# A change to a kernel

A Trainium2 kernel in Tile. Each change is traced through the code before it is run; then its result is given, and at the end why.

## The inputs

From the reference program:

~~~python
D_MODEL = 1024
BATCH = 1
SEQ = 512
DEPTH = 1
GRID_W = 64
CTX_LEN = 256
RET_HEADS = 4
RET_DK = 128
RET_DV = 128
RET_CHUNK = 128
GLA_HEADS = 4
GLA_DK = 64
GLA_DV = 128
GLA_RANK = 16
GLA_TAU = 16.0
GLA_CHUNK = 64
RET_WIDTH = RET_HEADS * RET_DV
GLA_WIDTH = GLA_HEADS * GLA_DV
D_MIX = RET_WIDTH + GLA_WIDTH
D_FF = 2816
N_MOD = 9
ROPE_BASE = 10000.0
EPS = 1e-6
IN_WIDTHS = (RET_HEADS * RET_DK, RET_HEADS * RET_DK, RET_WIDTH, RET_WIDTH,
             GLA_HEADS * GLA_DK, GLA_HEADS * GLA_DK, GLA_WIDTH, GLA_WIDTH, GLA_RANK, GLA_RANK)
IN_COLS = sum(IN_WIDTHS)
IN_SPLITS = tuple(int(v) for v in np.cumsum(IN_WIDTHS)[:-1])
N_ATTN_HEADS = 8
HEAD_DIM = 64
ATTN_WIDTH = N_ATTN_HEADS * HEAD_DIM
N_RG_BLOCKS = 8
RG_WIDTH = 512
RG_BLOCK = RG_WIDTH // N_RG_BLOCKS
MIX_WIDTH = ATTN_WIDTH + RG_WIDTH
IN_COLS_2 = 3 * ATTN_WIDTH + 2 * RG_WIDTH
DILATED_PATTERNS = ((128, 1), (512, 4), (2048, 16))
BAND_BLOCK = 64
ROPE_THETA = 10000.0
CONV_WIDTH = 4
RG_C = 8.0
def setup_inputs(seed=0):
    out = dict(first_inputs(seed))
    for name, value in second_inputs(seed + 1).items():
        if name != "x":
            out[name + "_2"] = value
    return out
def setup_inputs(seed=0):
    import zlib
    import numpy as np
    out = dict(_drawn_inputs(seed))
    spreads = {}
    factors = {'norm1_w': 5.843,
     'ret_norm_w': 6.61,
     'gla_norm_w': 6.976,
     'norm3_w': 6.271,
     'rg_a_b_2': 8.0,
     'rg_x_b_2': 8.0,
     'norm_cross_g_2': 8.0,
     'norm_mem_g_2': 6.988,
     'norm_mlp_g_2': 5.491}
    for name, (base, spread) in spreads.items():
        noise = np.random.default_rng([zlib.crc32(name.encode()), seed]).standard_normal(out[name].shape)
        drawn = base * np.exp(spread * noise) if base else spread * noise
        out[name] = jnp.asarray(drawn.astype(out[name].dtype))
    for name, factor in factors.items():
        out[name] = (out[name] * factor).astype(out[name].dtype)
    return out
~~~

## The kernel

This version passes the check below. Parts that the changes do not touch are left out, as marked.

~~~python
import math
from contextlib import ExitStack
import numpy as np
import concourse.bass as bass
import concourse.tile as tile
from concourse import mybir
from concourse.masks import make_identity
from concourse._compat import with_exitstack
F32 = mybir.dt.float32
F32R = mybir.dt.float32r
I32 = mybir.dt.int32
U8 = mybir.dt.uint8
AF = mybir.ActivationFunctionType
ALU = mybir.AluOpType
P = 128
D = 1024
NK = D // P
NL = 512
NC = 256
DFF = 2816
NF = DFF // P
DFF2 = 4096
EPS = 1e-6
FFN1_GROUPS = (6, 6, 5, 5)
FFN2_GROUPS = (8, 7, 7)
# ... lines 26 to 31 stand in the diff
FIRST = 7
MOST = {"as": 2, "at": 2, "gl": 2, "gs": 2, "gx": 2, "rs": 2, "cs": 2, "ctp": 2, "rgr": 2, "rgi": 2}
LEVELS = (1, 2, 4, 8, 16, 32)
VEC = {}
_n = 0
for _name, _w in (
    ("norm1_w", 8), ("norm2_w", 8), ("norm3_w", 8), ("final_norm_w", 8),
# ... lines 39 to 46 left out
class View:
# ... lines 48 to 53 left out
    def __getitem__(self, key):
        return self._with(lambda ap: ap[key], self._probe()[key])
# ... lines 56 to 65 left out
    def bitcast(self, dtype):
        return self._with(lambda ap: ap.bitcast(dtype), self._probe())
# ... lines 68 to 72 left out
class Planned(View):
    STRETCH = 256
    def __init__(self, make, key, dtype, shape):
        n = max(1, shape[1] // self.STRETCH) if len(shape) == 2 and key[0] != "pp" else 1
        super().__init__(self, (), tuple(shape), tuple(range(n)))
        self.make, self.key, self.dtype, self.got = make, key, dtype, None
        self.keys = (key,)
        self.writer, self.readers = [None] * n, [[] for _ in range(n)]
        self.first = self.last = None
        self.left = 0
    def __getitem__(self, key):
        v = super().__getitem__(key)
        if len(self.parts) > 1 and isinstance(key, tuple) and len(key) == 2 and isinstance(key[1], slice):
            at = range(self.shape[1])[key[1]]
# ... lines 87 to 93 left out
class Engine:
    def __init__(self, plan, name, engine):
        self._plan, self._name, self._engine = plan, name, engine
    def __getattr__(self, method):
        def call(*args, **kwargs):
            self._plan.add(self._name, self._engine, method, args, kwargs)
        return call
TABLES = {
    AF.Exp: (0, 6), AF.Tanh: (0, 2, 8, 10, 11, 18), AF.Sigmoid: (2,), AF.Silu: (18,), AF.Sin: (9, 18),
    AF.Sqrt: (3,), AF.Ln: (5, 6), AF.Gelu_apprx_tanh: (11,),
}
class Plan:
    HOP = 130
    HOPS = {("PE", "ACT"): 190, ("PE", "DVE"): 190, ("DVE", "PE"): 250, ("ACT", "PE"): 250}
    CHAIN = 130
# ... lines 109 to 116 stand in the diff
        self.caps[(pool.name, tag)] = bufs - spare
        t = Planned(lambda: pool.tile(shape, dtype, tag=tag, name=name, bufs=bufs), (pool.name, tag), dtype, shape)
        if most:
            t.keys += (("kind", kind),)
            self.caps[t.keys[1]] = most
        return t
    def add(self, name, engine, method, args, kwargs):
        outs = [args[0]] + ([kwargs["accum_out"]] if "accum_out" in kwargs else [])
        outs = [x for x in outs if isinstance(x, View)]
        ins = [x for x in list(args[1:]) + [v for k, v in kwargs.items() if k != "accum_out"] if isinstance(x, View)]
        i = len(self.ops)
        deps = set()
        for x in ins:
            deps.update(x.tile.writer[p] for p in x.parts)
        for x in outs:
            for p in x.parts:
                deps.add(x.tile.writer[p])
                deps.update(x.tile.readers[p])
        for x in ins:
            for p in x.parts:
                x.tile.readers[p].append(i)
# ... lines 138 to 140 left out
        deps.discard(None)
        deps.discard(i)
        tiles = {x.tile for x in ins + outs}
        for t in tiles:
            t.left += 1
            t.last = i
            if t.first is None:
                t.first = i
        func = None
# ... lines 150 to 156 stand in the diff
        if name == "PE":
            n = cols(args[0])
            rhs = args[2] if method == "matmul" else args[1]
            if method == "matmul" and rhs.tile.dtype == F32R and n >= 256:
                self.warm = True
                return 0.422 * n
            part = 1 if args[0].shape[0] != 64 else 0.75 if n == 64 else 0.53
# ... lines 164 to 170 stand in the diff
        if name == "ACT":
            return 93 + 0.833 * n + 93 * sum(isinstance(kwargs.get(k), View) for k in ("bias", "scale", "accum_out"))
        if name == "POOL":
            return 150 + 2.1 * n
        if method == "reciprocal":
            return 60 + 6.3 * n
        if method == "tensor_tensor_reduce":
            return 330 + 1.04 * n
        pointers = sum(isinstance(x, View) and x.shape == (128, 1) for x in args[1:])
        fast = method in ("tensor_copy", "tensor_scalar", "memset") and not any(x.tile.key[0] == "pp" for x in ins)
        return 66 + (0.53 if fast else 1.04) * n + 60 * pointers
    def issue(self):
        ops, n = self.ops, len(self.ops)
        waiting = [len(o[5]) for o in ops]
        after = [[] for _ in ops]
        for i, o in enumerate(ops):
            for d in o[5]:
                after[d].append(i)
        ready = [0.0] * n
        load = {}
        for key, cap in self.caps.items():
            load[key] = np.zeros(n + 1, np.int32)
        seen = set()
        for o in ops:
            for t in o[6]:
                if t not in seen:
                    seen.add(t)
                    for key in t.keys:
                        load[key][t.first : t.last + 1] += 1
        for key, v in load.items():
            assert v.max() <= self.caps[key], f"{key}: {v.max()} tiles at once for {self.caps[key]} places"
        free = {key: [0.0] * cap for key, cap in self.caps.items()}
        engines = sorted({o[0] for o in ops})
        avail = {e: [] for e in engines}
        for i in range(n):
            if waiting[i] == 0:
                avail[ops[i][0]].append(i)
# ... lines 208 to 214 left out
        def allowed(i):
            when = 0.0
            need = {}
            for t in ops[i][6]:
                if t not in ahead:
                    for key in t.keys:
                        k, first = need.get(key, (0, 0))
                        need[key] = k + 1, max(first, t.first)
            for key, (k, first) in need.items():
                if len(free[key]) < k:
                    return None
                if first > oldest and load[key][oldest:first].max() + k > self.caps[key]:
                    return None
                when = max(when, sorted(free[key])[k - 1])
            return when
        def pick(e):
            t0, choice = None, None
            cand = []
            for i in avail[e]:
                if i > oldest + self.WINDOW:
                    continue
                w = allowed(i)
                if w is not None:
                    cand.append((max(ready[i], w, clock[e]), i))
            if not cand:
                return None
            first = min(c[0] for c in cand)
# ... lines 242 to 247 stand in the diff
            if e == "ACT":
                stay = [c for c in now if ops[c[1]][8] is None or table in ops[c[1]][8]]
                old = min(now, key=lambda c: c[1])
                if stay and not (first - ready[old[1]] > self.PATIENCE):
                    now = stay
            c = min(now, key=lambda c: c[1])
            return c
        while oldest < n:
            for e in list(stale):
                best[e] = pick(e)
# ... lines 258 to 270 stand in the diff
            start[i] = t0
            stale.add(e)
            for t in tiles:
                begins = t not in ahead
                if begins:
                    for key in t.keys:
                        free[key].remove(min(free[key]))
                        if t.first > oldest:
                            load[key][oldest : t.first] += 1
                    ahead[t] = oldest
                left[t] -= 1
                if left[t] == 0:
                    for key in t.keys:
                        free[key].append(landed + self.HOP)
                        load[key][max(oldest, ahead[t]) : t.last + 1] -= 1
                    stale.update(engines)
                elif begins:
                    stale.update(engines)
            for j in after[i]:
                waiting[j] -= 1
                same = ops[j][0] == e
                hop = (0 if e in ("SP", "PE") else self.CHAIN) if same else self.HOPS.get((e, ops[j][0]), self.HOP)
                ready[j] = max(ready[j], landed + hop)
                if waiting[j] == 0:
                    avail[ops[j][0]].append(j)
                    stale.add(ops[j][0])
# ... lines 297 to 302 left out
        for i in order:
            name, engine, method, args, kwargs, _, tiles = ops[i][:7]
            begun = {t.key for t in tiles if t.got is None}
            args = [x.real() if isinstance(x, View) else x for x in args]
            kwargs = {k: x.real() if isinstance(x, View) else x for k, x in kwargs.items()}
            ins = getattr(engine, method)(*args, **kwargs).ins
            behind = {previous[key].name for key in (name, *begun) if key in previous}
# ... lines 310 to 316 left out
def tile_two_blocks(ctx: ExitStack, tc: tile.TileContext, a: dict, out: bass.AP, dbg=None):
    nc = tc.nc
    dbg = dbg or {}
    plan = Plan(tc)
    V, S_, G, T = (plan.engine(x, y) for x, y in (("DVE", nc.vector), ("ACT", nc.scalar), ("POOL", nc.gpsimd), ("PE", nc.tensor)))
    sync = plan.engine("SP", nc.sync)
    cp = ctx.enter_context(tc.tile_pool(name="cp", bufs=1))
    wp = ctx.enter_context(tc.tile_pool(name="wp", bufs=2))
    sp = ctx.enter_context(tc.tile_pool(name="sp", bufs=SLOTS))
    tp = ctx.enter_context(tc.tile_pool(name="tp", bufs=2))
    pp = ctx.enter_context(tc.tile_pool(name="pp", bufs=8, space=bass.MemoryType.PSUM))
    counter = [0]
    def fresh(base):
        counter[0] += 1
        return f"{base}_{counter[0]}"
    def slot(base="s"):
        return plan.tile(sp, [P, 512], F32, "s", fresh(base), SLOTS)
    def slotr(base="r"):
        return plan.tile(sp, [P, 512], F32R, "s", fresh(base), SLOTS)
# ... lines 336 to 339 left out
    def bank(base="p"):
        return plan.tile(pp, [P, 512], F32, "ps", fresh(base), 8, 0, base, MOST.get(base, 0))
    def wide4(base="w4"):
        return plan.tile(tp, [P, 1024], F32, "w4", fresh(base), 4)
    def small(cols, base="c", dt=F32):
        return plan.tile(cp, [P, cols], dt, fresh("t_" + base), fresh(base), 1)
# ... lines 346 to 348 left out
    ident = small(P, "ident")
    make_identity(nc, ident.handle())
    wide = small(P, "wide")
    V.memset(wide, 1.0)
    ones = wide[:, :1]
    vec = small(NVEC, "vec")
    sync.dma_start(vec, a["vecs"])
# ... lines 356 to 365 stand in the diff
        lo = plan.tile(wp, [P, 1024], F32R, "wl", fresh("wl"), WBUFS)
        split(hi[:, :cols], lo[:, :cols], raw[:, :cols], by)
        return hi, lo
    def split(dst_hi, dst_lo, src, by=V):
        S_.activation(dst_hi, src, AF.Copy)
        by.tensor_tensor(dst_lo, src, dst_hi.bitcast(F32), op=ALU.subtract)
    def product(dst, x, y, start=True, stop=True):
        T.matmul(dst, x[0], y[0], start=start, stop=False)
        T.matmul(dst, x[0], y[1], start=False, stop=False)
        T.matmul(dst, x[1], y[0], start=False, stop=stop)
    def gemm(outs, lhs, rhs):
        n = len(lhs)
        for k in range(n):
            for s, o in enumerate(outs):
                T.matmul(o, lhs[k][0], rhs[s][k][0], start=(k == 0), stop=False)
                T.matmul(o, lhs[k][0], rhs[s][k][1], start=False, stop=False)
        for k in range(n):
            for s, o in enumerate(outs):
                T.matmul(o, lhs[k][1], rhs[s][k][0], start=False, stop=(k == n - 1))
# ... lines 385 to 388 left out
    def wspare(ap, width=P):
        raw, parts = wraw(ap, 1024), []
        for i in range(2):
            two = slotr("sh"), slotr("sl")
            split(*two, raw[:, 512 * i : 512 * i + 512])
            parts += wcols(two, 512 // width, width)
        return parts
    def sumsq(parts, add=True, base="ss", by=V):
        n = parts[0][0].shape[-1]
        terms = []
        for i, (x, sc) in enumerate(parts):
            q = slot(base)[:, :n]
            S_.activation(q, x, AF.Square, scale=sc)
            if add and terms and i + 1 < len(parts):
                by.tensor_tensor(terms[0], terms[0], q, op=ALU.add)
            else:
                terms.append(q)
        return terms
    def colsum(terms, dst):
        n = terms[0].shape[-1] // P
        for t in range(n):
            for i, q in enumerate(terms):
                T.matmul(dst[:, t : t + 1], q[:, t * P : (t + 1) * P], ones, start=(i == 0), stop=(i == len(terms) - 1))
# ... lines 412 to 427 stand in the diff
            T.matmul(dst[:, t * P : (t + 1) * P], y[:, t : t + 1].to_broadcast([P, P]), ident, start=True, stop=True)
    def rstd(views, by=V):
        n = views[0].shape[-1]
# ... lines 431 to 436 stand in the diff
        spread(rstd(views, by), n // P, rb)
        return rb[:, :n]
    def factors(y, *scales):
        rb = bank("rb")
        spread(y, 4, rb)
        made = [slot("fac") for _ in scales]
        for t, sc in zip(made, scales):
            S_.activation(t, rb, AF.Copy, scale=sc)
        return made
    class Stream:
        def __init__(self, n, x):
            self.n, self.x, self.h = n, x, None
        def room(self):
            if self.n == 512:
                self.h = [(slotr("hh"), slotr("hl")) for _ in range(NK)]
            else:
                two = [slotr("h2") for _ in range(NK)]
                self.h = [(t[:, :NC], t[:, NC:]) for t in two]
# ... lines 455 to 458 left out
    def fill(st, a, b, rb, gain, shift):
        for k in range(NK):
            h = slot("h")[:, : b - a]
            V.scalar_tensor_tensor(h, st.x[k][:, a:b], gain(k), rb, op0=ALU.mult, op1=ALU.mult)
# ... lines 463 to 465 left out
    def renorm(gain, shift):
        def f(span):
# ... lines 468 to 470 left out
            fill(st, a, b, rms_rstd([x[:, a:b] for x in st.x]), gain(st), shift(st))
        return f
    def carry(gain):
        def f(o):
            if o == 0:
                lat.room()
            hi, lo = lat.h[o]
            S_.activation(hi, lat.x[o], AF.Copy, scale=gain(o))
            V.scalar_tensor_tensor(lo, lat.x[o], gain(o), hi.bitcast(F32), op0=ALU.mult, op1=ALU.subtract)
# ... lines 480 to 482 left out
    def gemm_span(lhs, span, pairs):
        st, a, b = span
        po = bank()[:, : b - a]
        gemm([po], lhs, [cutp(pairs, a, b)])
        return po
    def project(lhs, pairs_of, update, streams, after=None, each=None):
        whole = [(st, 0, st.n) for st in streams]
        for o in range(NK if after is None else NK - TAIL):
            ps = [bank()[:, : st.n] for st in streams]
# ... lines 492 to 503 left out
    def spans_of(streams):
        lat = streams[0]
        return [(lat, 0, 256), (lat, 256, 512), *((st, 0, st.n) for st in streams[1:])]
    def load(n, name, ap):
        per = 512 // n
        t = [slot(name) for _ in range(NK // per)]
        for k, x in enumerate(t):
            sync.dma_start(x, ap[:, per * k : per * k + per])
        return Stream(n, [t[k // per][:, (k % per) * n : (k % per + 1) * n] for k in range(NK)])
    mod = [[[small(1, "mod") for _ in range(NK)] for _ in range(2)] for c in range(2)]
    mod += [[small(NK, "mod") for _ in range(2 if c < 5 else 1)] for c in range(2, 9)]
# ... lines 515 to 527 stand in the diff
        t = small(8, "gain")
        V.tensor_scalar(t, mod[c][s], 1.0, None, op0=ALU.add)
        V.tensor_mul(t, t, col(name, 0, 8))
        return lambda k: t[:, k : k + 1]
    def shift_of(c, s):
        return lambda k: mod[c][s][:, k : k + 1]
    def half_gate(c, s):
        t = small(8, "gate")
        V.tensor_scalar(t, mod[c][s], 0.5, None, op0=ALU.mult)
        return lambda k: t[:, k : k + 1]
    dp = ctx.enter_context(tc.tile_pool(name="dp", bufs=1, space=bass.MemoryType.DRAM))
    md = plan.tile(dp, [P, 4, NL], F32, "md", "md", 1)
    def memory():
        mem.room()
        for k in range(NK):
            hi, lo = mem.h[k]
            gain = col("norm_mem_g_2", k)
            S_.activation(hi, mem.x[k], AF.Copy, scale=gain)
            V.scalar_tensor_tensor(lo, mem.x[k], gain, hi.bitcast(F32), op0=ALU.mult, op1=ALU.subtract)
        ck2 = [slot("ck") for _ in range(2)]
        for u in range(4):
# ... lines 549 to 555 stand in the diff
            V.tensor_mul(ck2[u // 2][:, (u % 2) * NC : (u % 2 + 1) * NC], po, memf[:, :NC])
            yield
        cv = [slot("cv") for _ in range(2)]
        for u in range(2):
            w = wspare(a["w_cv"][u][:, :1024], 256) + wspare(a["w_cv"][u][:, 1024:], 256)
            for m in range(2):
                po = bank()[:, :256]
                tok_major(w, mem.h, m, po)
                S_.activation(cv[m][:, u * 256 : (u + 1) * 256], po, AF.Copy, scale=y[:, m : m + 1])
# ... lines 565 to 573 stand in the diff
        for k in range(NK):
            gain, b = small(1, "gain"), mod[0][s][k]
            ada_first(1, s, k, junk)
            V.scalar_tensor_tensor(gain, mod[1][s][k], 1.0, col("norm1_w", k), op0=ALU.add, op1=ALU.mult)
            ada_first(0, s, k, junk)
            x = slot("xn")[:, : st.n]
            V.tensor_mul(x, st.x[k], rb)
            hi, lo = st.h[k]
            S_.activation(hi, x, AF.Identity, scale=gain, bias=b)
            S_.activation(x, x, AF.Identity, scale=gain, bias=b)
            V.tensor_sub(lo, x, hi.bitcast(F32))
            yield
    def conditions(s):
        t = wide4("cond")
# ... lines 588 to 601 stand in the diff
            T.matmul(sums[i], ups[i][k][0], lat.h[k][0], start=(k == 0), stop=False)
            T.matmul(sums[i], ups[i][k][0], lat.h[k][1], start=False, stop=False)
            T.matmul(sums[i], ups[i][k][1], lat.h[k][0], start=False, stop=(k == NK - 1))
    for k in range(NK):
        next(normal)
        for i in range(len(ups)):
            begin(i, k)
        for i in range(len(ups), min(FIRST, k + 2)):
# ... lines 610 to 619 stand in the diff
            if st not in made:
                made[st] = f(0 if st is lat else 1)
            return made[st]
        return get
    def log1p_exp_neg(x, cols):
        t = [small(cols, "l1p") for _ in range(6)]
        xa, n, r, e, z, s = t
        V.tensor_scalar(xa, x, -1.0, None, op0=ALU.mult)
        V.tensor_tensor(xa, xa, x, op=ALU.min)
        V.tensor_scalar(xa, xa, -87.0, None, op0=ALU.max)
        big = 12582912.0
        V.tensor_scalar(n, xa, 1.4426950408889634, big, op0=ALU.mult, op1=ALU.add)
# ... lines 632 to 638 left out
        V.tensor_scalar(n, n, 127.0, 8388608.0, op0=ALU.add, op1=ALU.mult)
        bits = small(cols, "bits", I32)
        V.tensor_copy(bits, n)
        V.tensor_mul(e, e, bits.bitcast(F32))
        V.tensor_scalar(z, e, 2.0, None, op0=ALU.add)
# ... lines 644 to 650 left out
        V.scalar_tensor_tensor(s, z, 2.0, s, op0=ALU.mult, op1=ALU.mult)
        return s
    def swiglu(streams, up, down, groups, gate, side=None, after=None, each=None, begun=(), ahead=0):
        f0, first = 0, ahead
        for g, F in enumerate(groups):
            hid = {st: [] for st in streams}
            def finish(span, t, hi, lo, p1, p3):
                _, x, y = span
# ... lines 659 to 661 left out
            def some(f, part):
                act = {st: slot("act") for st in part}
                for st in part:
                    if st.n == 512:
                        hid[st].append((slotr("hi"), slotr("lo")))
                    else:
                        t2 = slotr("hid")
                        hid[st].append((t2[:, :NC], t2[:, NC:]))
# ... lines 670 to 672 left out
                if g == 0 and f < LEAD and not first:
# ... lines 674 to 678 left out
                for j, w in enumerate(ws):
                    if not ps[j]:
                        ps[j] = [bank()[:, : st.n] for st in part]
# ... lines 682 to 685 left out
            for f in range(f0, f0 + F):
                some(f, streams[:1] if f < first else streams)
                if f == first - 1:
                    for e in range(first):
                        some(e, streams[1:])
                if side is not None:
                    side(f)
            def update(span, o, po):
                st, x, y = span
                V.scalar_tensor_tensor(st.x[o][:, x:y], po, gate(st)(o), st.x[o][:, x:y], op0=ALU.mult, op1=ALU.add)
# ... lines 696 to 709 stand in the diff
           renorm(per_stream(lambda s: gain_of("norm2_w", 4, s)), per_stream(lambda s: shift_of(3, s))), begun=sums, ahead=ALONE)
    for k in range(NK):
        dump(f"x1_{k}", lat.x[k])
        dump(f"c1_{k}", ctx_.x[k])
    hl_, hc_ = lat.h, ctx_.h
    xd = plan.tile(dp, [P, NK, NL], F32, "xd", "xd", 1)
    for k in range(NK):
        sync.dma_start(xd[:, k], xt[k])
    dec = small(8, "dec")
# ... lines 719 to 724 left out
    def fm(ap, with_ctx, evac):
        w = wcols(wload(ap))
        ps = [bank()] + ([bank()[:, :NC]] if with_ctx else [])
        if leading[0] > 0:
            leading[0] -= 1
            two = [ps[0], bank()]
            for i, span in enumerate(((0, 256), (256, 512))):
                gemm([two[i][:, :256]], w, [cutp(lat.h, *span)])
                evac(slice(*span), two[i][:, :256])
            if with_ctx:
                gemm([ps[1]], w, [ctx_.h])
                evac(None, ps[1])
            return
        gemm(ps, w, [lat.h] + ([ctx_.h] if with_ctx else []))
# ... lines 739 to 741 left out
    def keep(dst, scale=1.0, dst_c=None):
        def f(sl, po):
            if sl is None:
                S_.activation(dst_c, po, AF.Copy)
            else:
                S_.activation(dst[:, sl], po, AF.Copy, scale=scale)
        return f
    def times(dst, factor):
        return lambda sl, po: V.tensor_mul(dst[:, sl], po, factor[:, sl])
# ... lines 751 to 753 left out
    fm(a["w_rank"], True, keep(rank_l, 1.0, rank_c[:, :NC]))
# ... lines 755 to 758 left out
    onec = small(8, "onec")
    V.memset(onec, 1.0)
    lvl = plan.tile(sp, [P, 2048], U8, "s", "lvl", SLOTS)
    lvl = [lvl[:, i * NC : (i + 1) * NC] for i in range(len(LEVELS))]
# ... lines 763 to 767 left out
    gq = [slot("gq") for _ in range(2)]
    gk = [slot("gk") for _ in range(2)]
    gkc2 = slot("gkc")
    gkc = [gkc2[:, i * NC : (i + 1) * NC] for i in range(2)]
# ... lines 772 to 774 left out
    def log_gate(zdir, ft, h, n, c):
        base = 32 * zdir
        pz = bank("pz")[:, :n]
        T.matmul(pz, gw[base : base + 16, ft * P : (ft + 1) * P], h[base : base + 16, :n], start=True, stop=True)
        b = col("gla_gate_b_b" if zdir else "gla_gate_b_f", ft)
        e = slot("ge")[:, :n]
        S_.activation(e, pz, AF.Abs, bias=b)
        S_.activation(e, e, AF.Exp, scale=-1.0)
        S_.activation(e, e, AF.Ln, bias=1.0)
        g = slot("gg")[:, :n]
        V.tensor_scalar(g, pz, b, 0.0, op0=ALU.add, op1=ALU.min)
# ... lines 786 to 791 left out
    cum_l = [[log_gate(z, ft, rank_l, NL, slot("gc")) for z in range(2)] for ft in range(2)]
    cum_c = []
    for ft in range(2):
        c2 = slot("gcc")
        cum_c.append([log_gate(z, ft, rank_c, NC, c2[:, z * NC : (z + 1) * NC]) for z in range(2)])
    def value_units(ap, dst):
        for u in range(2):
            w = wwide(ap[u])
            for t in range(6):
                po = bank()[:, :256]
# ... lines 802 to 805 left out
                S_.activation(dst[t][:, u * 256 : (u + 1) * 256], po, AF.Copy)
    def value_pairs(ap):
        w, made = wwide(ap), []
        for t in range(6):
            po, two = bank()[:, :256], slotr("gv")
# ... lines 811 to 814 left out
            made.append((two[:, :256], two[:, 256:]))
            split(*made[-1], po)
        return made
    zmul = [None] * 8
    stat = plan.tile(cp, [P, 32], F32, "mstat", "mstat", 1)
    i16 = 1.0 / 16.0
    def head_out(h, o_ps, kind):
        sq = slot("osq")
        S_.activation(sq, o_ps, AF.Square)
        o = slot("o")
        S_.activation(o, o_ps, AF.Copy)
        zmul[h] = o
        return sq
    def head_stats(h, sq):
        st = bank("ost")
# ... lines 830 to 832 left out
    for ft in range(2):
# ... lines 834 to 837 left out
        fa = plan.tile(tp, [P, 6, 8], F32, "fa", fresh("fa"), 2)
        A128Q, A128K, A256Q, A256K, AXQF, AXQB = range(6)
        fc = plan.tile(tp, [P, 2, 4], F32, "fc", fresh("fc"), 2)
# ... lines 841 to 849 left out
        def scan(dst, src):
            n = src.shape[-1]
            V.tensor_tensor_scan(dst, onec[:, :n], src, 0.0, ALU.mult, ALU.add)
# ... lines 853 to 860 left out
        S_.activation(fa, fa, AF.Exp, scale=i16)
        S_.activation(fc, fc, AF.Exp, scale=i16)
        def c64(x):
            return x.rearrange("p (c t) -> p c t", t=64)
        def to_edge(cum, n, edge, e):
            V.tensor_sub(c64(e), c64(cum)[:, :, edge : edge + 1].to_broadcast([P, n // 64, 64]), c64(cum))
            S_.activation(e, e, AF.Exp, scale=i16)
            return e
        def decay(cum, n):
            e = slot("dc")[:, :n]
            S_.activation(e, cum, AF.Exp, scale=i16)
# ... lines 872 to 875 left out
        QF, QB = scaled(q, decay(bf, NL)), scaled(q, decay(bb, NL))
        KF, KB = scaled(k, to_edge(bf, NL, 63, slot("ed"))), scaled(k, to_edge(bb, NL, 0, slot("ed")))
        kx = slot("kx")
        KCF, KCB = scaled(kc, to_edge(cf, NC, 63, kx[:, :NC])), scaled(kc, to_edge(cb, NC, 0, kx[:, NC:]))
        def far(dst, src, f, c0, c1):
            V.tensor_tensor(c64(dst)[:, c0:c1], c64(src)[:, c0:c1],
# ... lines 882 to 897 left out
        over = wide4("over")
        low, high = slice(0, 64), slice(64, 128)
        for of, ob, o in ((XQF, XQB, over[:, :NL]), (KCF, KCB, over[:, NL : NL + NC])):
# ... lines 901 to 903 left out
        ctxk, ctxq = (KCF, over[:, NL : NL + NC]), (XQF, over[:, :NL])
        pg = [[slot("pg") for _ in range(4)] for _ in range(2)]
        q2 = slot("q2")
        S_.activation(q2, q, AF.Copy, scale=2.0)
        po = [bank("go") for _ in range(2)]
        def blocks(dst, x, y, r):
            for t in range(4):
                for s in range(2):
                    c = slice(t * P + 64 * s, t * P + 64 * s + 64)
                    T.matmul(dst[64 * s : 64 * s + 64, 64 * t : 64 * t + 64], x[r, c], y[r, c], start=True, stop=True)
# ... lines 914 to 939 left out
        for li, h in enumerate(LEVELS):
# ... lines 941 to 946 left out
            rb = b_[:, :, 1, 0:1].to_broadcast([P, nb, h])
# ... lines 948 to 960 left out
        for hh in range(2):
            h = 2 * ft + hh
            for t in range(4):
                for s in range(2):
                    rows, c = slice(64 * s, 64 * s + 64), slice(hh * NC + 64 * t, hh * NC + 64 * t + 64)
# ... lines 966 to 1007 left out
        V.tensor_reduce(mu, v3, axis=mybir.AxisListType.X, op=ALU.add)
        V.tensor_scalar(mu, mu, -1.0 / P, None, op0=ALU.mult)
        V.tensor_tensor(v3, v3, mu.unsqueeze(2).to_broadcast([P, 4, P]), op=ALU.add)
# ... lines 1011 to 1013 left out
    V.tensor_scalar(twice, ident, 1.0, None, op0=ALU.add)
# ... lines 1015 to 1055 left out
    for h in range(8):
        rb = bank("orb")
# ... lines 1058 to 1060 left out
    def projection(name, pairs, gate, after=None, each=None, nk=NK):
        def update(span, o, po):
            _, x, y = span
# ... lines 1064 to 1069 left out
    lat.x = xt = [slot("x") for _ in range(NK)]
# ... lines 1071 to 1103 left out
    V.tensor_scalar(ang, ang, invf, None, op0=ALU.mult)
# ... lines 1105 to 1122 left out
    V.tensor_scalar(psin, psin, sgn, None, op0=ALU.mult)
# ... lines 1124 to 1159 left out
    V.tensor_scalar(sp4, sp4, 4.0, None, op0=ALU.mult)
# ... lines 1161 to 1172 left out
    def attend(hp):
        pt = []
        for hh in range(2):
            r = slice(64 * hh, 64 * hh + 64)
            for i in range(4):
                ps = bank("as")
                q, (k, lo) = aq[hp][hh][:, i * P : (i + 1) * P], ak[hp]
                T.matmul(ps, q, k[hh], start=True, stop=False)
                T.matmul(ps, q[r], lo[r], start=False, stop=True)
                sm = slot("asm")
                mx = plan.tile(tp, [P, 1], F32, "mx", fresh("mx"), 4)
                dn = plan.tile(tp, [P, 1], F32, "dn", fresh("dn"), 4)
                V.tensor_tensor_reduce(sm, ps, lnc[i], -1.0, 3.0e38, ALU.add, ALU.min, accum_out=mx)
                S_.activation(sm, sm, AF.Exp, scale=-1.0, bias=mx, accum_out=dn)
                V.reciprocal(dn, dn)
                G.tensor_tensor(sm, sm, dn.to_broadcast([P, NL]), op=ALU.mult)
                pq = bank("at")
                for j in range(4):
                    T.transpose(pq[:, j * P : (j + 1) * P], sm[:, j * P : (j + 1) * P], ident)
                pt.append(slot("pt"))
                S_.activation(pt[-1], pq, AF.Copy)
        po = bank("ao")
        for i in range(4):
            for j in range(4):
                for hh in range(2):
                    h = 2 * hp + hh
                    T.matmul(po[64 * hh : 64 * hh + 64, i * P : (i + 1) * P], av[j][:, h * 64 : h * 64 + 64],
                             pt[4 * hh + i][:, j * P : (j + 1) * P], start=(j == 0), stop=(j == 3))
        o = slot("aov")
        S_.activation(o, po, AF.Copy)
# ... lines 1203 to 1205 left out
    def recur(*tiles):
        made = []
        for i in tiles:
            rgw = slot("rgw")
            sync.dma_start(rgw, a["rg_w"][:, i])
            for z in range(2):
                c = 4 * z + i
                pr, pi = bank("rgr"), bank("rgi")
                T.matmul(pr, rgw[:, (2 * z) * P : (2 * z + 1) * P], uc[i], start=True, stop=True)
                T.matmul(pi, rgw[:, (2 * z + 1) * P : (2 * z + 2) * P], uc[i], start=True, stop=True)
# ... lines 1216 to 1218 left out
                G.tensor_tensor(i_, i_, uc[i], op=ALU.mult)
                made.append((i, z, c, r_, i_, slot("rg_a")))
        for i, z, c, r_, i_, a_ in made:
            S_.activation(a_, r_, AF.Exp, scale=sp8[:, c : c + 1])
            S_.activation(r_, r_, AF.Tanh, scale=sp4[:, c : c + 1])
        for i, z, c, r_, i_, a_ in made:
# ... lines 1225 to 1265 left out
    ck2, cv = [slot("ck") for _ in range(2)], [slot("cv") for _ in range(2)]
    for i, t in enumerate(ck2 + cv):
        sync.dma_start(t, md[:, i])
    ck = [ck2[i // 2][:, (i % 2) * NC : (i % 2 + 1) * NC] for i in range(4)]
    cq = [slot("cq") for _ in range(4)]
    (crossf,) = factors(rstd(xt), 128.0 ** -0.5)
# ... lines 1272 to 1274 left out
    for h in range(4):
        pt = []
        for i in range(4):
            ps = bank("cs")[:, :NC]
            T.matmul(ps, cq[h][:, i * P : (i + 1) * P], ck[h], start=True, stop=True)
            mx = plan.tile(tp, [P, 1], F32, "mx", fresh("mx"), 4)
            dn = plan.tile(tp, [P, 1], F32, "dn", fresh("dn"), 4)
            V.tensor_reduce(mx, ps, axis=mybir.AxisListType.X, op=ALU.max)
            V.tensor_scalar(mx, mx, -1.0, None, op0=ALU.mult)
            sm = slot("csm")[:, :NC]
            S_.activation(sm, ps, AF.Exp, bias=mx, accum_out=dn)
            V.reciprocal(dn, dn)
            G.tensor_tensor(sm, sm, dn.to_broadcast([P, NC]), op=ALU.mult)
            pq = bank("ctp")
            for j in range(2):
                T.transpose(pq[:, j * P : (j + 1) * P], sm[:, j * P : (j + 1) * P], ident)
            pt.append(slot("cpt")[:, :NC])
            S_.activation(pt[-1], pq[:, :NC], AF.Copy)
        po = bank("co")
        for i in range(4):
            for j in range(2):
                T.matmul(po[:, i * P : (i + 1) * P], cv[j][:, h * P : (h + 1) * P], pt[i][:, j * P : (j + 1) * P],
                         start=(j == 0), stop=(j == 1))
        o = slot("cov")
        S_.activation(o, po, AF.Copy)
        mix.append(pair(o))
# ... lines 1301 to 1303 left out
    def last_norm(span):
        _, x, y = span
        rb = rms_rstd([t[:, x:y] for t in lat.x])
        for k in range(NK):
            o = slot("out")[:, : y - x]
            V.scalar_tensor_tensor(o, lat.x[k][:, x:y], col("norm_final_g_2", k), rb, op0=ALU.mult, op1=ALU.mult)
            sync.dma_start(out[:, k, x:y], o)
    (mlpf,) = factors(rstd(xt), 1.0)
    f0 = 0
    for g, F in enumerate(MLP_GROUPS):
        hid = []
        for f in range(f0, f0 + F):
            t, pr = slot("mact"), (slotr("hi"), slotr("lo"))
            def ev_m(sl, pl):
                V.scalar_tensor_tensor(t, pl, 0.0, mlpf, op0=ALU.max, op1=ALU.mult)
                S_.activation(t, t, AF.Square)
                split(*pr, t)
            fm(a["mlp_up"][f], False, ev_m)
            hid.append(pr)
        def update(span, o, po):
            _, x, y = span
            V.tensor_add(lat.x[o][:, x:y], po, lat.x[o][:, x:y])
        project(lambda o: wcols(wload(a[f"mlp_dn{g}"][o], F * P), F), lambda st: hid, update, [lat],
                last_norm if g == len(MLP_GROUPS) - 1 else None)
        f0 += F
    plan.issue()
def _units(w):
    k, m = w.shape
    t = w.reshape(k // P, P, m // P, P)
    return np.ascontiguousarray(t.transpose(2, 1, 0, 3)).reshape(m // P, P, k)
def _wide(w, width=256):
    k, m = w.shape
    t = w.reshape(k // P, P, m // width, width)
    return np.ascontiguousarray(t.transpose(2, 1, 0, 3)).reshape(m // width, P, (k // P) * width)
def _cols(v):
    return v.reshape(-1, P).T
def _fm(x):
    n, f = x.shape
    return np.ascontiguousarray(x.T.reshape(f // P, P, n).transpose(1, 0, 2))
def _constants():
    f32 = np.float32
    c = {}
    i = np.arange(NL)
    p = np.arange(P)
    freqs = (10000.0 ** (-np.arange(32, dtype=np.float64) / 32)).astype(f32)
    ang = np.zeros((P, NL), f32)
    row, colm = (i // 64).astype(f32), (i % 64).astype(f32)
    for b in range(2):
        src = row if b == 0 else colm
        for half in range(2):
            ang[64 * b + 32 * half : 64 * b + 32 * half + 32] = freqs[:, None] * src[None, :]
# ... lines 1355 to 1362 left out
    c["levels"] = np.stack([(x >= h) & (x < 2 * h) for h in LEVELS], axis=1).astype(f32).reshape(P, 64 * len(LEVELS))
    cm = np.ones((P, NL), f32)
    cm[:, ::64] = 0.0
    c["chunk_mask"] = cm
    d = np.abs(i[:, None] - i[None, :])
    cnt = (d <= 64).astype(np.int64) + ((d <= 256) & (d % 4 == 0)) + ((d <= 1024) & (d % 16 == 0))
    lc = np.where(cnt > 0, np.log(np.maximum(cnt, 1).astype(np.float64)), -1e30).astype(f32)
    c["log_count"] = np.ascontiguousarray(lc.reshape(4, P, NL).transpose(1, 0, 2))
    return c
def _arrange(inputs):
# ... lines 1373 to 1379 stand in the diff
        vecs[:, o : o + w] = v
    for name in ("norm1_w", "norm2_w", "norm3_w", "final_norm_w", "norm_mix_g_2", "norm_cross_g_2", "norm_mem_g_2",
                 "norm_mlp_g_2", "norm_final_g_2", "ada_b", "ret_norm_w", "gla_norm_w", "gla_gate_b_f",
                 "gla_gate_b_b", "conv_w_2", "conv_b_2", "rg_a_b_2", "rg_x_b_2", "rg_lambda_2"):
        put(name, _cols(g[name]))
    put("ret_decay", np.concatenate([g["ret_decay_f"][0], g["ret_decay_b"][0]])[None, :])
    r["cond"] = np.ascontiguousarray(np.broadcast_to(np.concatenate([g["c"][0], g["c_ctx"]])[None, :], (P, 2 * D)))
    r["vecs"] = vecs
    r["positions"] = np.ascontiguousarray(np.broadcast_to(g["positions_2"].reshape(1, NL), (P, NL)))
    w = g["ada_w"][0].reshape(D, 9, D)
    r["ada_w"] = np.ascontiguousarray(w.transpose(1, 2, 0)).reshape(9, NK, P, D)
    def ffn(pre, w1, w3, w2, groups):
        if w3 is not None:
            r[pre + "_up"] = np.ascontiguousarray(
                np.stack([_units(w1), _units(w3)], axis=1)).reshape(2 * NF, P, D)
# ... lines 1395 to 1408 left out
    rank = np.zeros((D, P), f32)
# ... lines 1410 to 1429 left out
    r["rg_w"] = rg.reshape(P, 4, 512)
    return r
def kernel(**inputs):
    import concourse.bacc as _bacc
    import concourse.tile as _tile
    from concourse import mybir as _mybir
    from concourse.bass_utils import run_bass_kernel_spmd as _run
# ... lines 1437 to 1443 left out
    out = nc.dram_tensor("out_0_dram", (P, NK, NL), _mybir.dt.float32, kind="ExternalOutput").ap()
# ... lines 1445 to 1448 left out
    return np.ascontiguousarray(got.transpose(2, 1, 0)).reshape(1, NL, D)
~~~

## The check

Each version is built for the chip and then run in the instruction-level simulator with its race detector on. The run must end, and the outputs must be finite and agree with the reference within bounds. A version can fail by a data race, a semaphore race, a deadlock, NaN or inf, wrong values, a read of memory that it has not written, or a refusal by the build. The simulator fills memory that was never written with NaN and refuses most reads of bytes that still belong to an earlier tile. Tile gives a tile its slot at its first write; tiles of one tag take their slots in the order in which the code first writes them, while other ready work may be reordered; a deadlock over slots is found when the kernel is built.

## Change 1, to the kernel above

~~~diff
--- before.py
+++ after.py
@@ -26,6 +26,8 @@
 MLP_GROUPS = (8, 8, 8, 8)
 SLOTS = 60
 WBUFS = 5
+RAWS = 4
+ARAWS = 2
 TAIL = 3
 LEAD = 2
 ALONE = 6
@@ -109,8 +111,18 @@
     SWITCH = 1300
     PATIENCE = 6000
     YIELD = 0.3
+    RUSH = 200
+    LANDING = 2000
     def __init__(self, tc):
-        self.tc, self.ops, self.caps, self.warm = tc, [], {}, False
+        self.tc, self.ops, self.caps, self.warm, self.urgent = tc, [], {}, False, False
+    def hurry(self):
+        plan = self
+        class Hurry:
+            def __enter__(self):
+                plan.urgent = True
+            def __exit__(self, *_):
+                plan.urgent = False
+        return Hurry()
     def engine(self, name, engine):
         return Engine(self, name, engine)
     def tile(self, pool, shape, dtype, tag, name, bufs, spare=0, kind=None, most=0):
@@ -150,7 +162,7 @@
         if name == "ACT":
             func = TABLES.get(kwargs.get("func", args[2] if len(args) > 2 else None))
         cost = self.cost(name, method, args, kwargs, outs, ins)
-        self.ops.append((name, engine, method, args, kwargs, deps, tiles, cost, func))
+        self.ops.append((name, engine, method, args, kwargs, deps, tiles, cost, func, self.urgent))
     def cost(self, name, method, args, kwargs, outs, ins):
         def cols(x):
             return int(np.prod(x.shape[1:]))
@@ -164,7 +176,7 @@
             if method == "transpose":
                 part = 0.5
             return part * max(1.69 * n * (1 if self.warm else 2), 213.0 if n < 64 else 107.0)
-        if name == "SP":
+        if method == "dma_start":
             x = outs[0] if outs else ins[0]
             return int(np.prod(x.shape)) * 4 / 360.0 + 50
         n = max(cols(x) for x in outs)
@@ -242,6 +254,9 @@
             if e in ("DVE", "ACT"):
                 i = min(c[1] for c in cand if c[0] <= first + 1.0)
                 soon = [c for c in cand if c[1] < i and c[0] - first <= self.YIELD * ops[i][7]]
+                rush = [c for c in cand if ops[c[1]][9] and c[0] - first <= self.RUSH]
+                if rush:
+                    return min(rush)
                 if soon:
                     first = min(soon, key=lambda c: c[1])[0]
             now = [c for c in cand if c[0] <= first + 1.0]
@@ -258,13 +273,13 @@
             stale.clear()
             e, c = min(((e, c) for e, c in best.items() if c is not None), key=lambda x: (x[1][0], x[1][1]))
             t0, i = c
-            name, engine, method, args, kwargs, deps, tiles, cost, func = ops[i]
+            name, engine, method, args, kwargs, deps, tiles, cost, func, _ = ops[i]
             if func is not None and table not in func:
                 table = func[0]
                 t0 += self.SWITCH
             end = t0 + cost
             clock[e] = end
-            landed = end + (2000 if e == "SP" else 0)
+            landed = end + (self.LANDING if method == "dma_start" else 0)
             avail[e].remove(i)
             done[i] = True
             order.append(i)
@@ -356,10 +371,12 @@
     def col(name, i=0, n=1):
         o, w = VEC[name]
         return vec[:, o + i : o + i + n]
-    def wraw(ap, cols):
-        raw = plan.tile(wp, [P, 1024], F32, "wr", fresh("wr"), 6)
-        sync.dma_start(raw[:, :cols], ap)
+    def wraw(ap, cols, queue=sync, tag="wr", n=RAWS):
+        raw = plan.tile(wp, [P, 1024], F32, tag, fresh(tag), n)
+        queue.dma_start(raw[:, :cols], ap)
         return raw
+    def araw(c, j):
+        return wraw(a["ada_w"][c, j], 1024, G, "wa", ARAWS)
     def wload(ap, cols=1024, by=V):
         raw = wraw(ap, cols)
         hi = plan.tile(wp, [P, 1024], F32R, "wh", fresh("wh"), WBUFS)
@@ -412,16 +429,18 @@
     def rsqrt(m, cols):
         y = plan.tile(tp, [P, 32], F32, "rs_y", fresh("rsy"), 2)[:, :cols]
         t = plan.tile(tp, [P, 32], F32, "rs_t", fresh("rst"), 2)[:, :cols]
-        V.tensor_scalar(y.bitcast(I32), m.bitcast(I32), 1, None, op0=ALU.logical_shift_right)
-        V.tensor_scalar(y.bitcast(I32), y.bitcast(I32), -1, 0x5F3759DF, op0=ALU.mult, op1=ALU.add)
-        for _ in range(3):
-            V.tensor_mul(t, y, y)
-            V.scalar_tensor_tensor(t, t, -0.5, m, op0=ALU.mult, op1=ALU.mult)
-            V.scalar_tensor_tensor(y, t, 1.5, y, op0=ALU.add, op1=ALU.mult)
+        with plan.hurry():
+            V.tensor_scalar(y.bitcast(I32), m.bitcast(I32), 1, None, op0=ALU.logical_shift_right)
+            V.tensor_scalar(y.bitcast(I32), y.bitcast(I32), -1, 0x5F3759DF, op0=ALU.mult, op1=ALU.add)
+            for _ in range(3):
+                V.tensor_mul(t, y, y)
+                V.scalar_tensor_tensor(t, t, -0.5, m, op0=ALU.mult, op1=ALU.mult)
+                V.scalar_tensor_tensor(y, t, 1.5, y, op0=ALU.add, op1=ALU.mult)
         return y
     def mean_eps(src, cols, scale):
         m = plan.tile(tp, [P, 32], F32, "rs_m", fresh("rsm"), 2)[:, :cols]
-        V.tensor_scalar(m, src, scale, EPS, op0=ALU.mult, op1=ALU.add)
+        with plan.hurry():
+            V.tensor_scalar(m, src, scale, EPS, op0=ALU.mult, op1=ALU.add)
         return m
     def spread(y, n, dst):
         for t in range(n):
@@ -431,6 +450,11 @@
         st = bank("st")
         colsum(sumsq([(x, 1.0) for x in views], by=by), st)
         return rsqrt(mean_eps(st[:, : n // P], n // P, 1.0 / D), n // P)
+    def rstd_rows(ap, n):
+        ss, junk = small(n // P, "ss"), wide4("junk")
+        for t in range(n // P):
+            S_.activation(junk, wraw(ap[t], 1024), AF.Square, accum_out=ss[:, t : t + 1])
+        return rsqrt(mean_eps(ss, n // P, 1.0 / D), n // P)
     def rms_rstd(views, by=V):
         n = views[0].shape[-1]
         rb = bank("rb")
@@ -515,13 +539,13 @@
     def ada(c, sets):
         junk = wide4("junk")
         for j in range(NK):
-            w = wraw(a["ada_w"][c, j], 1024)
+            w = araw(c, j)
             for s in sets:
                 V.tensor_tensor_reduce(junk, w, cond[s], 1.0, col("ada_b", NK * c + j), ALU.mult, ALU.add,
                                        accum_out=mod[c][s][:, j : j + 1])
             yield
     def ada_first(c, s, k, junk):
-        w = wraw(a["ada_w"][c, k], 1024)
+        w = araw(c, k)
         V.tensor_tensor_reduce(junk, w, cond[s], 1.0, col("ada_b", NK * c + k), ALU.mult, ALU.add,
                                accum_out=mod[c][s][k])
     def gain_of(name, c, s):
@@ -549,7 +573,7 @@
             po = bank()[:, :NC]
             gemm([po], wspare(a["w_ck"][u]), [mem.h])
             if u == 0:
-                y = rstd(mem.x)
+                y = rstd_rows(a["mem"], NC)
                 rb, memf = bank("rb"), slot("fac")
                 spread(y, 2, rb)
                 S_.activation(memf[:, :NC], rb[:, :NC], AF.Copy)
@@ -565,9 +589,12 @@
             yield
         for i, t in enumerate(ck2 + cv):
             sync.dma_start(md[:, i], t)
-    def first_norm(st):
-        rb = slot("rbs")[:, : st.n]
-        S_.activation(rb, rms_rstd(st.x), AF.Copy)
+    def first_factor(n, rows):
+        rb, made = bank("rb"), slot("rbs")[:, :n]
+        spread(rstd_rows(rows, n), n // P, rb)
+        S_.activation(made, rb[:, :n], AF.Copy)
+        return made
+    def first_norm(st, rb):
         s = 0 if st is lat else 1
         junk = wide4("junk")
         st.room()
@@ -588,14 +615,11 @@
         sync.dma_start(t, a["cond"][:, 1024 * s : 1024 * s + 1024])
         S_.activation(t, t, AF.Silu)
         return t
-    cond = [conditions(0), None]
+    latf = first_factor(NL, a["x"])
     lat = load(NL, "x", a["xT"])
     xt = lat.x
-    mem = load(NC, "mem", a["memT"])
-    early = memory()
-    for _ in range(2):
-        next(early)
-    normal = first_norm(lat)
+    cond = [conditions(0), None]
+    normal = first_norm(lat, latf)
     sums, ups = [], []
     def begin(i, *ks):
         for k in ks:
@@ -610,10 +634,9 @@
             ups.append(wcols(wload(a["ffn1_up"][i])) if i < WBUFS else wspare(a["ffn1_up"][i]))
             sums.append(bank())
             begin(i, *range(k + 1))
-    for _ in early:
-        pass
-    ctx_ = load(NC, "ctx", a["ctxT"])
-    cond[1] = conditions(1)
+    mem = load(NC, "mem", a["memT"])
+    early = memory()
+    ctx_ = Stream(NC, None)
     def per_stream(f):
         made = {}
         def get(st):
@@ -696,14 +719,22 @@
             project(lambda o: wcols(wload(down[g][o], F * P), F), lambda st: hid[st], update, streams,
                     after if g == len(groups) - 1 else None, each if g == len(groups) - 1 else None)
             f0 += F
-    normal = first_norm(ctx_)
+    def second_norm():
+        ctx_.x = load(NC, "ctx", a["ctxT"]).x
+        factor = first_factor(NC, a["ctx"])
+        cond[1] = conditions(1)
+        yield from first_norm(ctx_, factor)
+    normal = second_norm()
     rest = (step for c in range(2, 9) for step in ada(c, (0, 1) if c < 5 else (0,)))
     def ffn1_side(f):
-        if f < 4:
-            for _ in range(2):
+        if f < 2:
+            for _ in range(3 + f):
+                next(early, None)
+        elif f < ALONE - 1:
+            for _ in range(3):
                 next(normal, None)
-        else:
-            for _ in range(4 if f < 6 else 3):
+        if f >= ALONE - 2:
+            for _ in range(4):
                 next(rest, None)
     swiglu([lat, ctx_], a["ffn1_up"], [a[f"ffn1_dn{g}"] for g in range(len(FFN1_GROUPS))], FFN1_GROUPS,
            per_stream(lambda s: half_gate(2, s)), ffn1_side,
@@ -1373,7 +1404,8 @@
     f32 = np.float32
     g = {k: np.asarray(v) for k, v in inputs.items()}
     r = _constants()
-    r["xT"], r["ctxT"], r["memT"] = _fm(g["x"][0]), _fm(g["ctx"][0]), _fm(g["mem_2"][0])
+    for name, key in (("x", "x"), ("ctx", "ctx"), ("mem", "mem_2")):
+        r[name], r[name + "T"] = g[key][0].reshape(-1, P, D), _fm(g[key][0])
     vecs = np.zeros((P, NVEC), f32)
     def put(name, v):
         o, w = VEC[name]
~~~

### Trace

1. The hunks in order.
 - Constants: `RAWS = 4`, `ARAWS = 2`.
 - `Plan`: `RUSH`, `LANDING`, flag `urgent`, method `hurry`; the op tuple grows by one field; DMA cost and landing go by method rather than by queue.
 - `pick`: urgent DVE work may be taken early.
 - `wraw`: tag `wr` has 4 places; new `araw` loads `ada_w` through GpSimd into tag `wa` with 2 places.
 - `rsqrt`/`mean_eps`: the same operations under `hurry`.
 - `rstd_rows`: new, with tiles `ss` and `junk` and token-major DRAM inputs.
 - `memory`: `y` comes from `rstd_rows(a["mem"], NC)`.
 - `first_factor` is split out of `first_norm`. The prologue moves `memory` and the ctx load into `ffn1_side`.
 - `_arrange`: new arrays `x`, `ctx`, `mem`.

2. Tuple and planner. `add` appends ten fields ending in `func, self.urgent`; `issue` unpacks `..., tiles, cost, func, _ = ops[i]`, also ten. Other printed uses index 0, 5, 6, 7, 8, 9 or slice `[:7]`. `return min(rush)` returns a `(time, index)` pair, the same form as `c`. Every member of `cand` has already met `allowed(i)`, so rushing cannot bypass the reservation of places, and dependencies still come from `waiting`. Closed.

3. Space in `wp`. Before, six `wr` tiles of 1024 × 4 = 4096 bytes make 24 KiB; now 4 + 2 tiles make the same 24 KiB. Three added `ss` tiles hold 4, 2 and 2 columns. The growth is tiny; the total cannot be formed because several tiles are in omitted lines.

4. Can four `wr` places be too few? `issue` asserts program-order overlap against the cap. `wload` makes one raw, ended by its split. `wspare` makes one raw and ends it before returning, so a sum of two `wspare` calls holds one at a time. `rstd_rows` makes one raw per `t`, read at once by Square. `wwide` lies in omitted lines and cannot be counted. `araw` is read by one or two reduces immediately, so `wa` overlaps by one against two.

5. Is the GpSimd DMA legal, and does it deadlock? It moves float32 DRAM to a float32 SBUF tile, without cast or PSUM. The Trainium skill's DMA page gives plain DMAs from GpSimd as a valid software-generated path. It warns that descriptor generation can be held off by VectorE's two-port modes; that is a delay, not an unending wait. Each `wa` place is released by VectorE reduces that precede its next writer in the plan's global order, which also orders the POOL queue. No queue waits backwards along that order. Completion is by Tile's semaphore, not by queue order. Closed.

6. `rstd_rows` values. `_arrange` gives x (512,1024) as (4,128,1024), and ctx and mem as (2,128,1024). At t=0, `wraw(ap[0], 1024)` fills all 1024 columns with tokens 0–127 on partitions. Square with `accum_out=ss[:, 0:1]` sums 1024 squares per token. t=1 gives tokens 128–255; t=3 gives 384–511. Could the accumulator start from NaN in `ss`? The printed attention writes `accum_out=dn` on an unprepared `dn` and then takes its reciprocal, so the output is an overwrite. All columns of `ss` used by `mean_eps` are written, and the `1.0 / D` divisor matches 1024. Square produces no planner table constraint; `junk` is 1024 wide, matching its input.

7. Does the layout agree with `spread`? Old `colsum` wrote token t*128+p at row p, column t. New `ss` has that layout. `spread` multiplies a broadcast of `y[:, t:t+1]` by `ident`, giving y[j] in column j for every output row. For n=256, two blocks are written and `rb[:, :n]` reads precisely those. In `memory`, `rb[:, :NC]` is 256 columns, and `scale=y[:, m : m + 1]` uses m=0,1. Correct. `m` is a float32 tile of its own, so the bitcast sequence in `rsqrt` still works on it.

8. Trip counts of the generators. `memory` yields four times for `u` in range(4) and twice for the cv loop: six yields, then the stores. `ffn1_side(0)` calls it 3 times and `ffn1_side(1)` 4 times: 7 calls, the seventh reaching `sync.dma_start(md[:, i], t)`. So all of `md` is written before its later reads. `second_norm` has eight yields; f=2,3,4 give 9 calls, so all eight h pairs exist after f=4.

9. Is ctx read too early? At f=5 the code runs `for e in range(first): some(e, streams[1:])` before `side(5)`. Step 8 completed ctx at f=4, so this passes by one stage. `ctx_.x` is `None` only until f=2; `swiglu` reads `st.n` meanwhile, and printed reads of `ctx_.x` follow. `cond[1]` is assigned at f=2, before `rest` starts at f=4. `first_norm` itself calls `ada_first` with s=1 after that assignment.

10. Gate timing. `rest` takes 4 steps at f=4 and 4 at f=5: eight j trips, so `mod[2]` has all eight columns for both sets. The g=0 `project`, which calls `half_gate(2,s)`, comes after f=5. From f=4 to 21 there are 18 × 4 = 72 calls for 56 steps. `mod[4]` and `mod[3]` are finished well before the last group's renorm. Closed.

11. `w4` has four places. At the start: one Square junk, which ends before `conditions(0)`; then cond 0 and the lat junk. Side 0: cond 0 plus mem junk. At f=2 the ctx Square junk ends before `conditions(1)` is written. At f=4: cond 0, cond 1, ctx junk possibly, ada junk, which is four. Successive ada junks do not overlap. Exactly at the cap, inside it.

12. PSUM banks. Seven `sums` are held after the prologue; the lat `rb` ended before them. After f=0, if it consumes sums 0 and 1, five remain; `po` and `rb` of memory u=0 make seven of eight. After f=2, one remains with the ctx `rb`. `rstd_rows` uses no bank, unlike the old `st`. The consuming lines of `some` are omitted in part, but `if not ps[j]` shows banks are taken only when none was begun.

13. `s` places, cap 60. At side 1: lat.x 8, lat.h 16, mem.h 8, ck 2, memf 1, cv 2, eight spare weight tiles, lat hidden 4: about 49. At side 2, memory is gone: lat 24, ctx x 4, factor 1, h 8, hidden 6, plus x. At f=5 with ctx: 24 + 12 + 12 lat hidden + up to 6 ctx hidden + act, about 55. The prologue holds 8 + 1 + 16 + 8 + 1 = 34. All below 60.

14. `rs_y` has two places; `y` of memory lives from side 0 to side 1, and no other `rstd` is printed between them. One live tile, closed. The new inputs' DRAM declarations lie in omitted lines of `kernel`; `_arrange` supplies them in `r` under the names read.

15. Forecast. No fault emerged. The riskiest new access is the ctx read at f=5 before `side(5)`; `elif f < ALONE - 1` with three steps for f=2,3,4 closes it. The remaining doubt is unseen `wwide` against four places and the unsummed space. A pass is expected.

Verdict before the run: it passes the check (chance of passing: 85 in 100).

### Result

The version passed the check. It also gave the right result on a Trainium2 chip.

## Why change 1 passed

A near version read memory that it had not written, or went out of bounds:

~~~text
RuntimeError: Attempt to read data for sbuf tensor mod_72_84 (id: 11) accessed memory that's uninitialized
~~~

From that version to this one:

~~~diff
--- before.py
+++ after.py
@@ -731,8 +731,8 @@
             for _ in range(3 + f):
                 next(early, None)
-        elif f < ALONE:
-            for _ in range(2):
+        elif f < ALONE - 1:
+            for _ in range(3):
                 next(normal, None)
-        else:
+        if f >= ALONE - 2:
             for _ in range(4):
                 next(rest, None)
~~~

The easiest place to break is the new schedule of side work, since `half_gate(2, s)` reads `mod[2][s]` in the first group's `project`, right after f=5. `FFN1_GROUPS` starts with 6, so `rest` must have made eight `ada` steps for c=2 by then.

Here `if f >= ALONE - 2` runs four steps at f=4 and four at f=5: all eight columns. The near version ran `rest` only in the `else` of `elif f < ALONE`, thus from f=6, after that group's `project`.

Its message fits. `small` draws two numbers from `fresh`: `ident` 1 and 2, `wide` 3 and 4, `vec` 5 and 6. The 32 one-column `mod` tiles take 7 to 70, so `mod_72` is the next one, `mod[2][0]`, the latent gate. The number assumes no draw in left-out lines. That is the tile read unwritten. The rule, from the check: bytes must be written before they are read.

The same lines guard ctx. Its work runs at `f == first - 1` (f=5), before `side(5)`. Three `normal` calls at each of f=2, 3 and 4 finish its eight `h` pairs; the near version's two per call reach six. That second fault is likely there, but its run stopped on `mod` first.

The trace in hindsight. Step 10 decided it: "eight j trips, so `mod[2]` has all eight columns" is the condition the near version breaks. Steps 8 and 9 add the order of the memory work (7 calls) and of ctx (9 calls), both correct. Step 15 calls the ctx read the riskiest; the near run stopped on the gate instead.

Step 11 is false: "ctx junk possibly, ada junk, which is four. Exactly at the cap". At f=4 the `normal` calls end before `rest` begins, so the ctx junk's last use precedes the ada junk: cond 0, cond 1 and one junk make three of four.

Steps 4, 12 and 14 rested partly on left-out lines (`wwide`, `some`, the DRAM declarations), and step 3 left the space total unformed; the pass settles them for this build. Step 6 inferred the overwriting `accum_out` from the attention code; the right values agree.

To carry over. When generator work is moved into a loop's side calls, count the calls made before each consumer in program order, including consumers that run after the group's last side call and those that run before it.
